# A change to a kernel

A Trainium2 kernel in raw Bass. Each change is traced through the code before it is run; then its result is given, and at the end why.

## The inputs

From the reference program:

~~~python
D_MODEL = 1024
BATCH = 1
SEQ = 512
DEPTH = 1
SSD_HEADDIM = 64
SSD_HEADS = 24
SSD_INNER = SSD_HEADS * SSD_HEADDIM
SSD_GROUPS = 4
SSD_STATE = 128
SSD_CONV = 5
SSD_CHUNK = 128
SSD_BC = 2 * SSD_GROUPS * SSD_STATE
XBC_DIM = SSD_INNER + SSD_BC
S5_GROUP = 16
S5_WIDTH = 768
S5_GROUPS = S5_WIDTH // S5_GROUP
S5_STATE = 64
N_BRANCHES = 2
IN_COLS = SSD_INNER + XBC_DIM + 2 * SSD_HEADS + S5_WIDTH + N_BRANCHES * D_MODEL
SPLITS = (SSD_INNER, SSD_INNER + XBC_DIM, SSD_INNER + XBC_DIM + 2 * SSD_HEADS,
          SSD_INNER + XBC_DIM + 2 * SSD_HEADS + S5_WIDTH)
N_EXPERTS = 16
EXPERT_FF = 2816
CAPACITY_FACTOR = 2
DEEPNORM_ALPHA = (2.0 * DEPTH) ** 0.25
DEEPNORM_BETA = (8.0 * DEPTH) ** -0.25
LN_EPS = 1e-5
RMS_EPS = 1e-5
F32 = jnp.float32
kernel_name = "hybrid_ssd_s5_ec_moe_deepnorm"
~~~

The reference program's inputs, by name, type and shape:

~~~text
x: float32 [1, 512, 1024]
w_in: float32 [1, 1024, 6960]
conv_w: float32 [1, 5, 2560]
conv_b: float32 [1, 2560]
ssd_a_log_f: float32 [1, 24]
ssd_a_log_b: float32 [1, 24]
ssd_dt_bias_f: float32 [1, 24]
ssd_dt_bias_b: float32 [1, 24]
ssd_d: float32 [1, 24]
ssd_norm_g: float32 [1, 1536]
w_out_ssd: float32 [1, 1536, 1024]
s5_a_re_f: float32 [1, 48, 64]
s5_a_im_f: float32 [1, 48, 64]
s5_log_step_f: float32 [1, 48]
s5_a_re_b: float32 [1, 48, 64]
s5_a_im_b: float32 [1, 48, 64]
s5_log_step_b: float32 [1, 48]
s5_b_re: float32 [1, 48, 64, 16]
s5_b_im: float32 [1, 48, 64, 16]
s5_c_re: float32 [1, 48, 16, 64]
s5_c_im: float32 [1, 48, 16, 64]
s5_d: float32 [1, 768]
w_glu_a: float32 [1, 768, 1024]
w_glu_b: float32 [1, 768, 1024]
w_o: float32 [1, 1024, 1024]
ln1_g: float32 [1, 1024]
ln1_b: float32 [1, 1024]
w_router: float32 [1, 1024, 16]
w_e1: float32 [1, 16, 1024, 2816]
w_e3: float32 [1, 16, 1024, 2816]
w_e2: float32 [1, 16, 2816, 1024]
ln2_g: float32 [1, 1024]
ln2_b: float32 [1, 1024]
~~~

## The kernel

This version passes the check below. Parts that the changes do not touch are left out, as marked.

~~~python
from contextlib import ExitStack
import numpy as np
import concourse.bass as bass
from concourse import mybir
F32 = mybir.dt.float32
ALU = mybir.AluOpType
ACT = mybir.ActivationFunctionType
AX = mybir.AxisListType
P = 128
D_MODEL, SEQ = 1024, 512
KT = D_MODEL // P
TT = SEQ // P
HEADS, HEADDIM, GROUPS = 24, 64, 4
HG = HEADS // GROUPS
GI = HG * HEADDIM
INNER = HEADS * HEADDIM
XBC = INNER + 2 * GROUPS * P
CONV = 5
S5_W, S5_K, S5_P = 768, 16, 64
S5_G = S5_W // S5_K
# ... lines 21 to 27 stand in the diff
COL_Z, COL_XBC = 0, INNER
COL_DT = COL_XBC + XBC
COL_U = COL_DT + 2 * HEADS
COL_GA = COL_U + S5_W
COL_GB = COL_GA + D_MODEL
EXPERTS, FF = 16, 2816
CAP = 2 * SEQ // EXPERTS
PAIRS = EXPERTS // 2
BANKS = [(512 * i, min(512, FF - 512 * i)) for i in range(6)]
# ... lines 37 to 40 left out
ALPHA = 2.0 ** 0.25
# ... lines 42 to 48 left out
class Space:
    def __init__(self, arena, at, end):
        self.arena, self.at, self.end = arena, at, end
    def take(self, *shape, parts=P):
        n = int(np.prod(shape))
        v = self.arena[0:parts, self.at:self.at + n]
        self.at += n
        assert self.at <= self.end, (self.at, self.end)
        if len(shape) > 1:
            names = "abcdef"[:len(shape)]
            v = v.rearrange(f"p ({' '.join(names)}) -> p {' '.join(names)}", **dict(zip(names, shape)))
        return v
class Steps:
    def __init__(self, eng, sem):
        self.eng, self.sem, self.n = eng, sem, 0
    def done(self, ins):
        ins.then_inc(self.sem, 1)
        self.n += 1
        return ins
    def wait(self):
        self.eng.wait_ge(self.sem, self.n)
    def link(self, ins):
        self.done(ins)
        self.wait()
def last(ap, n):
    s = list(ap.shape)
    return ap.unsqueeze(len(s)).to_broadcast(s + [n])
def mid2(ap, n):
    return ap.unsqueeze(2).to_broadcast([ap.shape[0], ap.shape[1], n, ap.shape[2]])
def first(ap, n):
    return ap.unsqueeze(1).to_broadcast([ap.shape[0], n, ap.shape[1]])
def weight_slices():
# ... lines 81 to 83 left out
    s += [("w_in", 0, KT, COL_XBC + 512 * i, 512) for i in range(XBC // 512)]
    s += [("w_in", 0, KT, COL_Z + GI * g, GI) for g in range(GROUPS)]
    for n in range(2):
        s += [("glu_b", 0, 6, 512 * n, 512), ("glu_a", 0, 6, 512 * n, 512),
              ("w_out", 0, 6, 512 * n, 512), ("w_out", 6, 6, 512 * n, 512)]
    s += [("w_o", 0, KT, 0, 512), ("w_o", 0, KT, 512, 512)]
# ... lines 90 to 98 stand in the diff
        at += n
        behind.append(max([v for v in range(u) if places[v] < at and places[v] + sizes[v] > places[u]], default=None))
    return places, behind
def encoder(nc, A, out):
    SL = weight_slices()
    GROUPS_E = expert_groups()
    group_at = {g: i for i, g in enumerate(GROUPS_E)}
    unit_size = [2 * FF if g[0] < 2 else BANKS[g[2]][1] // P * D_MODEL for g in GROUPS_E for e in range(2)]
# ... lines 107 to 113 left out
    NW = 2
# ... lines 115 to 119 left out
    toep_dram = nc.dram_tensor("toeplitz_scratch", (S5_W, (2 * T - 1) * S5_K), F32, kind="Internal").ap()
    with ExitStack() as ctx:
        WORDS = 57040
        arena = ctx.enter_context(nc.sbuf_tensor("arena", [P, WORDS], F32))
# ... lines 124 to 137 stand in the diff
        W0 = WORDS - NW * KT * 512
# ... lines 139 to 150 stand in the diff
        vbd = x_nat.rearrange("p a b -> p (a b)").rearrange("p (n g d r c) -> p n g d r c", n=2, g=QB, d=2, r=2)
        U = S.take(GP, NC)
        M = S.take(GP, P)
        vc = S.take(2, QB, 2, 2, (T + 1) * S5_K)
        wc = S.take(QB, 2, 2, T * S5_K)
# ... lines 156 to 164 left out
        eye2, d_diag, d_col = S.take(S5_K, parts=32), S.take(GP, S5_K, parts=32), S.take(GP, parts=32)
# ... lines 166 to 168 left out
        fine, coarse = S.take(2, 2 * GP, FINE), S.take(2, 2 * GP, NC // FINE)
        cos_t, sin_t = S.take(2, QB, NC), S.take(2, QB, NC)
        zr, zi, t1, t2, sr, si = (S.take(QB, NC) for _ in range(6))
        E = Space(arena, S.at, s5_end)
# ... lines 173 to 179 stand in the diff
        gstage = S.take(512)
        ang, ang_half = y5[:, 0:LEVELS * 2 * GP], gstage[:, 0:LEVELS * 2 * GP]
        Z_AHEAD = 2
        S = Space(arena, R.at, top)
        xs = S.take(TT, INNER)
# ... lines 185 to 197 left out
        S = Space(arena, S.at, top)
        dmat, uf, emat, gmat = S.take(HG, P), S.take(HG, P), S.take(HG, P), S.take(2, HG, P)
        S = Space(arena, S2.at - 4 * SEQ, top)
        rhs_f, rhs_b = S.take(HG, P), S.take(HG, P)
        S = Space(arena, late_at, top)
        small_at = S.at
# ... lines 204 to 212 stand in the diff
        sg = S.take(2, 2, TT, 512)
# ... lines 214 to 234 stand in the diff
        sin_done v_ready w_ready rot_angle rot_sin rot_ready gate_ps gate_copied g_stored sg_loaded bd_ready
        toep_ps toep_built toep_stored toep_loaded wT_ps wT_copied F_ps F_read par_ready conv_tap sel_built
        tab_ready X_ready y5_ps y5_copied y5_stored yT5_loaded ysT_ready slice_used dve_step act_step
        pool_step m_cleared maps_cleared xbc_ps xbc_raw conv_done silu_done nat_ps nat_copied z_ps z_silu
# ... lines 239 to 245 stand in the diff
        x_loaded = [sem(f"x_loaded_{i}") for i in range(TT)]
        slice_loaded = [sem(f"slice_loaded_{i}") for i in range(NW)]
# ... lines 248 to 251 left out
        for g in GROUPS_E:
            which, p, j = g
# ... lines 254 to 262 left out
        def _(sp):
# ... lines 264 to 278 left out
            def slices(i0, i1):
                for i in range(i0, i1):
# ... lines 281 to 283 left out
                    src = w_rows[name].rearrange("(k p) n -> p k n", p=P)[:, k0:k0 + nk, c0:c0 + w]
                    sp.dma_start(wring[:, i % NW, 0:nk, 0:w], src).then_inc(slice_loaded[i % NW], 16)
            def toeplitz_blocks(q):
                sp.wait_ge(s.toep_built, q + 1)
                sp.dma_start(toep_dram.rearrange("(g j) w -> j g w", j=2 * S5_K)[:, QB * q:QB * q + QB, :],
                             toep.rearrange("p g i k -> p g (i k)")).then_inc(s.toep_stored, 16)
                sp.wait_ge(s.toep_stored, 16 * (q + 1))
                for b in range(2):
                    for t in range(T):
                        r0 = b * T * S5_K + t * S5_K
                        src = toep_dram.rearrange("(g b j) w -> b j g w", b=2, j=S5_K)[
                            b, :, QB * q:QB * q + QB, (T - 1 - t) * S5_K:(2 * T - 1 - t) * S5_K]
                        sp.dma_start(M[r0:r0 + S5_K, QB * q:QB * q + QB, b * T * S5_K:(b + 1) * T * S5_K], src).then_inc(s.toep_loaded, 16)
            def y_to_dram(q):
                sp.wait_ge(s.y5_copied, q + 1)
                for b in range(2):
                    for t in range(T):
                        r0 = b * T * S5_K + t * S5_K
# ... lines 302 to 307 stand in the diff
                    r0 = b * T * S5_K + t * S5_K
                    sp.dma_start(U[r0:r0 + S5_K], u_dram.rearrange("(g b j) s c -> b s j g c", b=2, j=S5_K)[b, t]).then_inc(s.u_loaded, 16)
            slices(FIRST_GATE + 1, FIRST_GATE + 2)
            sp.wait_ge(s.m_cleared, 1)
# ... lines 312 to 321 left out
            sp.wait_ge(s.gate_ready, (GROUPS - 1) * TT)
            sp.wait_ge(s.y5_stored, 16 * 2 * T * NQ)
            sp.dma_start(ty5, y_dram.rearrange("(n p) t c -> p n (t c)", p=P)).then_inc(s.yT5_loaded, 16)
            slices(FIRST_MIX + 1, FIRST_MIX + 2)
            sp.wait_ge(s.yt_copied, 3 * GROUPS * TT)
            sp.wait_ge(s.g_stored, 16 * GATES)
            for half in range(2):
                for j in range(2):
                    sp.dma_start(sg[:, half, j], g_dram[2 * half + j]).then_inc(s.sg_loaded, 16)
            slices(FIRST_MIX + 2, len(SL))
            sp.wait_ge(s.mix_ps, 1)
# ... lines 333 to 339 stand in the diff
                which, p, j = GROUPS_E[u // 2]
# ... lines 341 to 349 stand in the diff
                sp.dma_start(arena[:, unit_place[u]:unit_place[u] + n_], src).then_inc(unit_loaded[u % LANDINGS], 16)
            for c in range(TT):
                sp.wait_ge(*((s.ln2_ready, c + 1) if c < TT - 1 else (s.ln2_last, 1)))
                sp.dma_start(out[0][P * c:P * c + P], acc[:, c, :]).then_inc(s.out_stored, 16)
            sp.wait_ge(s.out_stored, 16 * TT)
# ... lines 355 to 376 left out
        def _(pool):
# ... lines 378 to 380 left out
            for m, step, op in ((ident, 1, ALU.is_equal), (m_le, 1, ALU.is_ge), (m_gt, -1, ALU.is_gt), (m_ge, -1, ALU.is_ge), (m_lt, 1, ALU.is_gt)):
                pool.affine_select(out=m, in_=ones, pattern=[[step, P]], compare_op=op, fill=0.0, base=0,
                                   channel_multiplier=-step).then_inc(s.consts_ready, 1)
            pool.iota(chunk_no, pattern=[[1, NC]], base=0, channel_multiplier=0,
                      allow_small_or_imprecise_dtypes=True).then_inc(s.consts_ready, 1)
# ... lines 386 to 390 left out
            def rotated(out, x, y, ready=None):
# ... lines 392 to 405 left out
                else:
                    ins.then_inc(ready, 1)
                    n.wait()
# ... lines 409 to 418 left out
            def tables(q, d):
                gs = slice(GP * d + QB * q, GP * d + QB * q + QB)
                if q >= 1:
                    pool.wait_ge(s.X_ready, 2 * (q - 1) + d + 1)
# ... lines 423 to 428 stand in the diff
            for q in range(NQ):
                for d in range(2):
# ... lines 431 to 436 left out
            for i in range(GROUPS * TT):
# ... lines 438 to 443 left out
                pool.tensor_tensor(rhs_b, first(m_ge, HG), last(da[:, c, b], P), ALU.mult).then_inc(s.mats_ready, 1)
                if i == 0:
                    pool.wait_ge(s.silu_done, 20)
                if i >= 1:
                    pool.wait_ge(s.g_ready, i)
# ... lines 449 to 457 stand in the diff
                pool.tensor_tensor(acc[:, c, :], acc[:, c, :], lnrow[:, 1, :], ALU.add).then_inc(s.ln2_ready, 1)
        @block.scalar
        def _(act):
            n = Steps(act, s.act_step)
            def f(out, in_, func, **kw):
                return act.activation(out, in_, func, **kw)
            for d, side in enumerate("fb"):
                act.dma_start(par_raw[:, 3 * d, :], A["s5_a_re_" + side][0].rearrange("(g b) p -> g (b p)", b=2)).then_inc(s.params_loaded, 16)
                act.dma_start(par_raw[:, 3 * d + 1, :], A["s5_a_im_" + side][0].rearrange("(g b) p -> g (b p)", b=2)).then_inc(s.params_loaded, 16)
                act.dma_start(ls_raw[:, d, :], A["s5_log_step_" + side][0].rearrange("(g b) -> g b", b=2)).then_inc(s.params_loaded, 16)
            for r, name in enumerate(("s5_c_re", "s5_c_im")):
                for q in range(GP // 8):
                    for b in range(2):
                        act.dma_start(c_nat[:, q, r, b * S5_P:(b + 1) * S5_P],
# ... lines 472 to 478 stand in the diff
                act.dma_start(dt_bias[:, c], A["ssd_dt_bias_" + side][0].partition_broadcast(P)).then_inc(s.broadcasts_loaded, 16)
                act.dma_start(a_neg[:, c], A["ssd_a_log_" + side][0].partition_broadcast(P)).then_inc(s.broadcasts_loaded, 16)
            act.dma_start(d_row, A["ssd_d"][0].partition_broadcast(P)).then_inc(s.broadcasts_loaded, 16)
            for r, name in enumerate(("s5_b_re", "s5_b_im")):
                act.dma_start(b_raw[:, r], A[name][0].rearrange("(g b) p k -> (b p) g k", b=2)).then_inc(s.b_loaded, 16)
            act.wait_ge(s.par_ready, 1)
            f(small[:, 0], par[:, :, 2, :], ACT.Exp).then_inc(s.step_exp, 1)
            act.wait_ge(s.lr_ready, 1)
            f(small[:, 3], small[:, 1], ACT.Tanh, scale=0.5).then_inc(s.tanh_done, 1)
            act.wait_ge(s.theta_ready, 1)
            f(small[:, 5], small[:, 4], ACT.Sin)
            f(small[:, 6], small[:, 4], ACT.Sin, scale=0.5).then_inc(s.sin_done, 1)
            for c in range(S5_W // P):
                act.wait_ge(s.u_ps, c + 1)
                f(uT[:, c, :].rearrange("p (s c) -> p c s", s=T), ps[:, c % 2, :].rearrange("p (c s) -> p c s", s=T),
                  ACT.Copy).then_inc(s.u_copied, 1)
# ... lines 495 to 530 left out
                act.dma_start(g_dram[t // TT, :, t % TT, :], gstage).then_inc(s.g_stored, 16)
            act.wait_ge(s.maps_cleared, 3)
# ... lines 533 to 538 stand in the diff
            f(e_cs[:, :, 0:H], seg[:, 0], ACT.Exp)
            f(e_cs[:, :, H:2 * H], seg[:, 1], ACT.Exp)
            f(w_end[:, :, 0:H], seg[:, 2], ACT.Exp)
            f(w_end[:, :, H:2 * H], seg[:, 3], ACT.Exp)
            f(e_all, ps[:, 6, 0:8 * H].rearrange("p (c h) -> p c h", c=TT), ACT.Exp).then_inc(s.seg_exp, 1)
# ... lines 544 to 562 left out
            for b in range(XBC // 512 + 1):
# ... lines 564 to 570 left out
                for j in range(4):
                    i = 4 * (b - 1) + j
                    if 0 <= i < 16:
                        act.wait_ge(s.nat_ps, i + 1)
                        src = ps[:, 2 + i % 2, :].rearrange("p (c w) -> p c w", c=TT)
# ... lines 576 to 598 left out
            def y_copied(i):
                g, c = divmod(i, TT)
                act.wait_ge(s.yt_ps, i + 1)
                for j in range(3):
                    f(yT[:, 3 * g + j, P * c:P * c + P], ps[:, 1, P * j:P * (j + 1)], ACT.Copy,
                      scale=norm_g[:, 3 * g + j:3 * g + j + 1]).then_inc(s.yt_copied, 1)
# ... lines 605 to 608 left out
            for i in range(GROUPS * TT):
# ... lines 610 to 618 left out
                elif c == TT - 2:
                    act.wait_ge(s.yT5_loaded, 16)
                    for k in range(S5_W // P):
                        f(ysT[:, k, :].rearrange("p (c s) -> p c s", s=T), ty5[:, k, :].rearrange("p (s c) -> p c s", s=T),
                          ACT.Copy).then_inc(s.ysT_ready, 1)
# ... lines 624 to 632 left out
            def mix_transposed(c):
                for j in range(2):
                    act.wait_ge(s.mixT_ps, 2 * c + j + 1)
                    if c >= 2:
                        act.wait_ge(s.wo_ps, 2 * (c - 1))
                    f(mixT[:, c % 2, 4 * j:4 * j + 4, :].rearrange("p a b -> p (a b)"), ps[:, 2 * j, :], ACT.Copy).then_inc(s.mixT_copied, 1)
# ... lines 639 to 672 stand in the diff
                    f(hid[:, c0:c0 + w], ps[:, i, 0:w], ACT.Silu).then_inc(s.silu_half, 1)
            def hidden_columns(p, banks):
                for i in banks:
                    c0, w = BANKS[i]
                    act.wait_ge(s.hidT_ps, 6 * p + i + 1)
                    f(hid[:, c0:c0 + w], ps[:, i, 0:w], ACT.Copy).then_inc(s.hidT_copied, 1)
            def expert_rows(p):
                for j in range(2 if p + 1 < PAIRS else 1):
                    act.wait_ge(s.y_ps, 2 * p + j + 1)
# ... lines 682 to 691 stand in the diff
                    token_columns(p + 1)
                expert_rows(p)
            for c in range(TT):
                act.wait_ge(s.ln2_var, c + 1)
                f(mv[:, c, 2:3], mv[:, c, 1:2], ACT.Sqrt, bias=eps_col).then_inc(s.ln2_std, 1)
                if c < TT - 1:
                    act.wait_ge(s.ln2_rows, 2 * c + 2)
                    act.wait_ge(s.ln2_scale, c + 1)
                    f(acc[:, c, :], acc[:, c, :], ACT.Copy, scale=mv[:, c, 3:4]).then_inc(s.ln2_scaled, 1)
        @block.tensor
        def _(pe):
            def mm(out, lhsT, rhs, a, z):
                return pe.matmul(out, lhsT, rhs, start=a, stop=z)
# ... lines 705 to 724 left out
            def parameters_transposed():
                pe.wait_ge(s.params_loaded, 16 * PARAMS)
                pe.wait_ge(s.ls_filled, 1)
                for r in range(2):
                    for q in range(GP // 8):
                        pe.transpose(ps[:, 2 + r, P * q:P * q + P], c_nat[:, q, r, :], ident)
# ... lines 731 to 738 stand in the diff
                    w, i0 = slice_wait(), i
                if i == 1:
# ... lines 741 to 752 left out
            def gate(t, bank):
# ... lines 754 to 756 left out
                for k in range(KT):
                    r = mm(ps[:, bank, :], xT[:, k, P * c:P * c + P], gate_w[0][:, k, :], k == 0, k == KT - 1)
                r.then_inc(s.gate_ps, 1)
# ... lines 760 to 765 stand in the diff
                mm(ps[:, 5, 96 * i:96 * i + 96].rearrange("p (c h) -> p c h", c=TT), m, da[:, :, c0:c0 + H], True, True)
            mm(ps[:, 6, 0:8 * H].rearrange("p (c h) -> p c h", c=TT), ones, da, True, True).then_inc(s.seg_ps, 1)
            def toeplitz(q):
# ... lines 769 to 772 left out
                for d in range(2):
                    i0 = 0 if d == 0 else S5_K
                    for g in range(QB):
                        at = (d * QB + g) * 64
# ... lines 777 to 827 left out
            for b in range(XBC // 512 + 1):
# ... lines 829 to 839 left out
                for j in range(4):
                    i = 4 * (b - 1) + j
                    if 0 <= i < 16:
# ... lines 843 to 845 left out
                        src = xc[:, j, :] if i < 12 else bT[:, i - 12, :]
# ... lines 847 to 951 left out
            def mix_transposed(c):
# ... lines 953 to 955 left out
                else:
                    pe.wait_ge(s.mixT_copied, 2 * c)
                for j in range(2):
                    for k in range(4):
# ... lines 960 to 966 stand in the diff
                if c >= 2:
                    pe.wait_ge(s.wo_read, 2 * (c - 1))
                for j in range(2):
                    if c == 0:
# ... lines 971 to 1005 stand in the diff
                for e in range(2):
                    u = 2 * group_at[g] + e
# ... lines 1008 to 1027 stand in the diff
                            if k == 0 and which:
                                pe.wait_ge(s.silu_half, 6 * p + i + 1)
                            for e in range(2):
                                at = FF * (k % 2) + c0
                                r = mm(ps[64 * e:64 * e + 64, i, 0:n_], xin[:, k, 64 * e:64 * e + 64], w[e][:, at:at + n_], k == 0, k == KT - 1)
                            if k == KT - 1:
                                r.then_inc(s.up_ps, 1)
# ... lines 1035 to 1059 left out
            def scatter(p):
                for k in range(2 * TT):
# ... lines 1062 to 1066 left out
                    mm(ps[:, 6 + k % 2, :], selgT[:, c, :], ye[:, 512 * j:512 * j + 512], True, True).then_inc(s.sc_ps, 1)
            def gates_transposed(p):
                pe.wait_ge(s.sel_ready, p + 1)
                pe.wait_ge(s.hidT_copied, 6 * p + 3)
                for k in range(TT):
                    r = pe.transpose(ps[:, 2, P * k:P * k + P], selg[:, k].rearrange("p a b -> p (a b)"), ident)
                r.then_inc(s.selT_ps, 1)
# ... lines 1074 to 1082 stand in the diff
                up(p, 1)
                turn(p)
                if p:
# ... lines 1086 to 1090 left out
                else:
                    pe.wait_ge(s.hidT_copied, 6 * PAIRS)
# ... lines 1093 to 1103 left out
        def _(dve):
            n = Steps(dve, s.dve_step)
            tt, ts, stt = dve.tensor_tensor, dve.tensor_scalar, dve.scalar_tensor_tensor
# ... lines 1107 to 1125 left out
            def maps(q):
# ... lines 1127 to 1133 left out
                for d in range(2):
# ... lines 1135 to 1146 left out
                    else:
                        ins.then_inc(s.v_ready, 1)
                        n.wait()
# ... lines 1150 to 1155 left out
            dve.wait_ge(s.params_loaded, 16 * PARAMS)
            for d in range(2):
                r = dve.tensor_copy(par_raw[:, 3 * d + 2, :].rearrange("g (b p) -> g b p", b=2), last(ls_raw[:, d, :], S5_P))
            r.then_inc(s.ls_filled, 1)
            dve.wait_ge(s.vec_ps, 1)
            for r in range(2):
                n.done(dve.tensor_copy(c_map[:, r].rearrange("p g k -> p (g k)"), ps[:, 2 + r, 0:GP * S5_K]))
# ... lines 1163 to 1169 stand in the diff
            n.wait()
            n.done(tt(d_diag, first(eye2, GP), last(d_col, S5_K), ALU.mult))
            a_re, a_im = par[:, :, 0, :], par[:, :, 1, :]
# ... lines 1173 to 1355 left out
            for i in range(GROUPS * TT):
# ... lines 1357 to 1378 left out
                dve.tensor_tensor_reduce(out=y0, in0=ty[:, 3], in1=ty[:, 3], scale=1.0, scalar=0.0, op0=ALU.mult, op1=ALU.add,
                                         accum_out=rms[:, i % 2, 0:1]).then_inc(s.gate_ready, 1)
# ... lines 1381 to 1389 left out
            for hf in range(2):
# ... lines 1391 to 1398 left out
                for c in range(TT):
# ... lines 1400 to 1406 left out
                    tt(o, o, tmix, ALU.add).then_inc(s.mix_ready, 1)
            def moments(x, c, ready):
                for j in range(2):
                    n.done(dve.bn_stats(stats[:, j, :], x[:, 512 * j:512 * j + 512]))
                n.wait()
                dve.bn_aggr(mv[:, c, 0:2], stats).then_inc(ready, 1)
            def centred(x, out, c):
# ... lines 1414 to 1451 stand in the diff
                    dve.wait_ge(s.xin_ps, 2 * p)
                    dve.wait_ge(s.selT_ps, p)
                tt(sel, numbers, last(slotv[:, :, 2 * p:2 * p + 2], CAP), ALU.is_equal).then_inc(s.sel_built, 1)
                dve.wait_ge(s.sel_built, p + 1)
                tt(selg, sel, last(aff[:, :, 2 * p:2 * p + 2], CAP), ALU.mult).then_inc(s.sel_ready, 1)
            def hidden(p):
                for i, (c0, w) in enumerate(BANKS):
                    dve.wait_ge(s.silu_half, 6 * p + i + 1)
                    dve.wait_ge(s.up_ps, 12 * p + 6 + i + 1)
# ... lines 1461 to 1511 left out
~~~

## The check

Each version is built for the chip and then run in the instruction-level simulator with its race detector on. The run must end, and the outputs must be finite and agree with the reference within bounds. A version can fail by a data race, a semaphore race, a deadlock, NaN or inf, wrong values, a read of memory that it has not written, or a refusal by the build. The simulator fills memory that was never written with NaN and refuses most reads of bytes that still belong to an earlier tile.

## Change 1, to the kernel above

~~~diff
--- before.py
+++ after.py
@@ -21,7 +21,7 @@
 GP = S5_G // 2
 T = 4
 NC = SEQ // T
-PARAMS = 22
+PARAMS = 24
 QB = 4
 NQ = GP // QB
 FINE = 16
@@ -90,9 +90,13 @@
     return s
 def expert_groups():
     return [g for p in range(PAIRS) for g in [(w, p, j) for w in range(2) for j in range(ROW_BLOCKS)] + [(2, p, j) for j in range(BLOCKS)]]
-def ring_places(sizes, start, end):
+def ring_places(sizes, start, end, aside):
     at, places, behind = start, [], []
     for u, n in enumerate(sizes):
+        if u in aside:
+            places.append(aside[u])
+            behind.append(None)
+            continue
         if at + n > end:
             at = start
         places.append(at)
@@ -124,14 +128,14 @@
         ps = ctx.enter_context(nc.psum_tensor("ps", [P, 8, 512], F32))
         def sem(name):
             return ctx.enter_context(nc.semaphore(name))
-        C = Space(arena, 0, 2300)
+        C = Space(arena, 0, 2316)
         ident, eps_col = C.take(P), C.take(1)
         late_at = C.at
         m_le, m_gt, m_ge, m_lt, ones = (C.take(P) for _ in range(5))
         chunk_no = C.take(NC)
         conv_w, conv_b = C.take(XBC // P, CONV), C.take(XBC // P)
         dt_bias, a_neg = C.take(2 * HEADS), C.take(2 * HEADS)
-        d_row, norm_g = C.take(HEADS), C.take(INNER // P)
+        d_row, norm_g, ln1_cols = C.take(HEADS), C.take(INNER // P), C.take(2, KT)
         dtime = C.take(TT, 2 * HEADS)
         da, w_end, e_cs, e_all = (C.take(TT, 2 * HEADS) for _ in range(4))
         C0 = C.at
@@ -139,12 +143,13 @@
         wring = Space(arena, W0, WORDS).take(NW, KT, 512)
         R = Space(arena, C0, W0)
         xT = R.take(KT, SEQ)
-        top = W0 - KT * EXPERTS - S5_W // P * SEQ - INNER // P * SEQ
+        router_words = 2 * KT * EXPERTS + 2 * EXPERTS
+        top = W0 - router_words - S5_W // P * SEQ - INNER // P * SEQ
         H = Space(arena, top, W0)
         yT = H.take(INNER // P, SEQ)
         s5_end = H.at
         ysT = H.take(S5_W // P, SEQ)
-        w_r = H.take(KT, EXPERTS)
+        w_r, logit_rows = H.take(2, KT, EXPERTS), H.take(2, EXPERTS)
         uT = ysT
         S = Space(arena, R.at, s5_end)
         x_nat = S.take(TT, D_MODEL)
@@ -173,7 +178,7 @@
         b_raw, c_nat = E.take(2, GP, S5_K), E.take(GP // 8, 2, P)
         par_raw = E.take(6, P, parts=GP)
         ls_raw = E.take(2, 2, parts=GP)
-        vec_a, vec_b, vec_d = E.take(P, parts=120), E.take(P, parts=INNER // P), E.take(2 * S5_K, parts=GP)
+        vec_a, vec_b, vec_d = E.take(P, parts=120), E.take(P, parts=INNER // P + 2 * KT), E.take(2 * S5_K, parts=GP)
         rot_flat = [rot[:, r].rearrange("p l d g -> p (l d g)") for r in range(2)]
         X = S.take(2, 2, 2, QB, NC)
         y5 = S.take(QB * NC)
@@ -204,9 +209,10 @@
         mix = S.take(TT, D_MODEL)
         mixT = S.take(2, KT, P)
         mix_end = S.at
+        aside_at = S.at
         x_res = S.take(TT, D_MODEL)
+        lnrow = S.take(2, D_MODEL)
         h = S.take(TT, D_MODEL)
-        lnrow = S.take(2, D_MODEL)
         stats, mv = S.take(2, 6), S.take(TT, 4)
         hT = S.take(KT, P)
         ring_at = S.at
@@ -214,21 +220,27 @@
         sg_u = S.take(TT, 512)
         tmix = S.take(512)
         m_bank = ((0, 2, 3, 4), (1, 5, 6, 7))
+        def x_bank(c, j):
+            return 0 if c == TT - 1 and j else 1
         o_bank = ((3, 4), (6, 7))
         acc = x_res
-        unit_place, unit_behind = ring_places(unit_size, ring_at, WORDS)
+        ASIDE = 7
+        unit_place, unit_behind = ring_places(unit_size, ring_at, WORDS, {ASIDE: aside_at})
         S = Space(arena, small_at, mix_end)
         slot_no = S.take(CAP)
-        logit, ex_t = S.take(TT, EXPERTS), S.take(TT, EXPERTS)
-        sm = S.take(4, TT)
-        top8 = S.take(CAP // 8, 8, parts=EXPERTS)
         aff, slotv = S.take(TT, EXPERTS), S.take(TT, EXPERTS)
+        S3 = Space(arena, S.at, small_at + D_MODEL)
+        logit, ex_t = S3.take(TT, EXPERTS), S3.take(TT, EXPERTS)
+        sm = S3.take(3, TT)
+        top64 = S3.take(2, CAP, parts=EXPERTS)
+        threshold = S3.take(1, parts=EXPERTS)
+        work = S3.take(2 * P, parts=EXPERTS)
+        ones_l, m_le_l = S3.take(P), S3.take(P)
+        over = Space(arena, S3.at, mix_end).take(TT, 2, EXPERTS)
+        hid = S.take(FF)
         sel, selg = S.take(TT, 2, CAP), S.take(TT, 2, CAP)
         selgT = S.take(TT, P)
         xin = S.take(KT, P)
-        S3 = Space(arena, S.at, mix_end)
-        affT, work, cum = (S3.take(SEQ, parts=EXPERTS) for _ in range(3))
-        hid = S.take(FF)
         ye = hT.rearrange("p a b -> p (a b)")
         names = """b_loaded params_loaded broadcasts_loaded consts_ready xT_ps xT_copied vec_ps u_ps u_copied u_stored u_loaded
         dt_ps dt_abs dt_exp dt_ln da_ready seg_ps seg_exp ls_filled step_exp lr_ready tanh_done theta_ready
@@ -239,7 +251,8 @@
         xw_ready st_ps carried cb_ps segm_ps segm_exp mats_ready g_ready yd_ps y_read gate_ready rms_sqrt
         yn_ready yt_ps yt_copied mix_ps mix_sig mix_read glu_done mix_ready mixT_ps mixT_copied wo_ps wo_read
         var_ready std_ready h_ready xres_loaded ln_loaded hT_ps hT_copied wr_loaded logit_ps max_ready
-        rexp_done aff_ready affT_ps affT_copied slotT_ready slot_ps slots_ready sel_ready xin_ps xin_copied
+        rexp_done aff_ready affT_ps late_consts threshold_ready threshold_ps over_ready slot_ps wr_scaled rows_ps
+        sel_ready xin_ps xin_copied
         selT_ps selT_copied up_ps silu_half hid_ready hidT_ps hidT_copied y_ps ye_copied sc_ps acc_added group_used ln2_var
         ln2_std ln2_rows ln2_scale ln2_scaled ln2_ready ln2_last out_stored""".split()
         sems = {n: sem(n) for n in names}
@@ -302,6 +315,7 @@
                         dst = y_dram.rearrange("(g b k) t c -> b t k g c", b=2, k=S5_K)[b, t, :, QB * q:QB * q + QB, :]
                         sp.dma_start(dst, y5[r0:r0 + S5_K].rearrange("p (g c) -> p g c", g=QB)).then_inc(s.y5_stored, 16)
             slices(0, FIRST_GATE + 1)
+            sp.dma_start(w_r[:, 0], A["w_router"][0].rearrange("(k p) e -> p k e", p=P)).then_inc(s.wr_loaded, 16)
             sp.wait_ge(s.u_stored, 16 * (S5_W // P))
             for b in range(2):
                 for t in range(T):
@@ -333,7 +347,6 @@
             sp.dma_start(x_res, A["x"][0].rearrange("(t p) d -> p t d", p=P)).then_inc(s.xres_loaded, 16)
             for i, name in enumerate(("ln1_g", "ln1_b")):
                 sp.dma_start(lnrow[:, i, :], A[name][0].partition_broadcast(P)).then_inc(s.ln_loaded, 16)
-            sp.dma_start(w_r, A["w_router"][0].rearrange("(k p) e -> p k e", p=P)).then_inc(s.wr_loaded, 16)
             w_e = [A["w_e1"][0], A["w_e3"][0], A["w_e2"][0]]
             sp.wait_ge(s.mix_ready, 2 * TT)
             for u, n_ in enumerate(unit_size):
@@ -341,9 +354,11 @@
                 w = w_e[which][2 * p + u % 2]
                 rows = (256 * j, 2) if which < 2 else (BANKS[j][0], BANKS[j][1] // P)
                 src = w[rows[0]:rows[0] + P * rows[1]].rearrange("(p k) d -> p (k d)", k=rows[1])
-                if unit_place[u] + n_ > W0 - KT * EXPERTS and unit_behind[u] is None:
+                if u == ASIDE:
+                    sp.wait_ge(s.h_ready, TT)
+                elif unit_place[u] + n_ > W0 - router_words and unit_behind[u] is None:
                     sp.wait_ge(s.wo_ps, 2 * TT)
-                    sp.wait_ge(s.logit_ps, TT)
+                    sp.wait_ge(s.max_ready, TT)
                 freed = [v for v in (unit_behind[u], u - LANDINGS) if v is not None and v >= 0]
                 if freed:
                     sp.wait_ge(*group_released[GROUPS_E[max(freed) // 2]])
@@ -423,6 +438,10 @@
                 rotated([x[:, d].rearrange("p g (j i) -> p g j i", i=FINE) for x in (cos_t, sin_t)],
                         [mid2(fine[:, r, gs, :], NC // FINE) for r in range(2)],
                         [last(coarse[:, r, gs, :], FINE) for r in range(2)], s.tab_ready)
+            pool.wait_ge(s.par_ready, 1)
+            pool.wait_ge(s.wr_loaded, 16)
+            n.link(pool.tensor_tensor(w_r[:, 1], w_r[:, 0], last(ln1_cols[:, 1], EXPERTS), ALU.mult))
+            pool.tensor_tensor(w_r[:, 0], w_r[:, 0], last(ln1_cols[:, 0], EXPERTS), ALU.mult).then_inc(s.wr_scaled, 1)
             pool.wait_ge(s.rot_ready, 1)
             powers(fine, 0)
             powers(coarse, FINE.bit_length() - 1)
@@ -449,9 +468,12 @@
                 pool.tensor_tensor(uf, first(m_le, HG), last(dtime[:, c, f], P), ALU.mult)
                 n.link(pool.tensor_tensor(dmat, first(m_ge, HG), last(dtime[:, c, b], P), ALU.mult))
                 pool.tensor_tensor(dmat, dmat, uf, ALU.add).then_inc(s.mats_ready, 1)
-            pool.wait_ge(s.wo_ps, 2 * TT)
+            pool.wait_ge(s.mixT_ps, 2)
+            n.link(pool.memset(ones_l, 1.0))
+            pool.affine_select(out=m_le_l, in_=ones_l, pattern=[[1, P]], compare_op=ALU.is_ge, fill=0.0, base=0,
+                               channel_multiplier=-1).then_inc(s.late_consts, 1)
             pool.iota(slot_no, pattern=[[1, CAP]], base=1, channel_multiplier=0,
-                      allow_small_or_imprecise_dtypes=True).then_inc(s.slots_ready, 1)
+                      allow_small_or_imprecise_dtypes=True).then_inc(s.late_consts, 1)
             pool.wait_ge(s.ln_loaded, 64)
             for c in range(TT - 1):
                 pool.wait_ge(s.ln2_scaled, c + 1)
@@ -472,7 +494,10 @@
                                        A[name][0].rearrange("(g b) k p -> b g k p", b=2)[b, 8 * q:8 * q + 8]).then_inc(s.params_loaded, 16)
             act.dma_start(vec_a[0:100], A["conv_w"][0].rearrange("k (t p) -> (k t) p", p=P)).then_inc(s.params_loaded, 16)
             act.dma_start(vec_a[100:120], A["conv_b"][0].rearrange("(t p) -> t p", p=P)).then_inc(s.params_loaded, 16)
-            act.dma_start(vec_b, A["ssd_norm_g"][0].rearrange("(t p) -> t p", p=P)).then_inc(s.params_loaded, 16)
+            r0 = 0
+            for name, rows in (("ssd_norm_g", INNER // P), ("ln1_g", KT), ("ln1_b", KT)):
+                act.dma_start(vec_b[r0:r0 + rows], A[name][0].rearrange("(t p) -> t p", p=P)).then_inc(s.params_loaded, 16)
+                r0 += rows
             act.dma_start(vec_d, A["s5_d"][0].rearrange("(g j) -> g j", j=2 * S5_K)).then_inc(s.params_loaded, 16)
             for d, side in enumerate("fb"):
                 c = slice(d * HEADS, (d + 1) * HEADS)
@@ -533,6 +558,8 @@
             block_diagonal(0)
             for t in range(EARLY):
                 gate(t, t % 2)
+            act.wait_ge(s.rows_ps, 1)
+            n.done(f(logit_rows.rearrange("p r e -> p (r e)"), ps[:, 7, 0:2 * EXPERTS], ACT.Copy))
             act.wait_ge(s.seg_ps, 1)
             H = HEADS
             seg = ps[:, 5, 0:16 * H].rearrange("p (k c h) -> p k c h", k=4, c=TT)
@@ -639,34 +666,36 @@
             def deviation(c):
                 act.wait_ge(s.var_ready, c + 1)
                 f(mv[:, c, 2:3], mv[:, c, 1:2], ACT.Sqrt, bias=eps_col).then_inc(s.std_ready, 1)
-            def h_transposed(c):
+            def x_transposed(c):
                 for j in range(2):
                     act.wait_ge(s.hT_ps, 2 * c + j + 1)
                     if c >= 1:
                         act.wait_ge(s.logit_ps, c)
-                    f(hT[:, 4 * j:4 * j + 4, :].rearrange("p a b -> p (a b)"), ps[:, 1, :], ACT.Copy).then_inc(s.hT_copied, 1)
-            for c in range(TT + 3):
-                if 3 <= c:
-                    h_transposed(c - 3)
+                    f(hT[:, 4 * j:4 * j + 4, :].rearrange("p a b -> p (a b)"), ps[:, x_bank(c, j), :], ACT.Copy).then_inc(s.hT_copied, 1)
+            def exponents(c):
+                act.wait_ge(s.max_ready, c + 1)
+                f(ex_t[:, c, :], logit[:, c, :], ACT.Exp, scale=-1.0, bias=sm[:, 0, c:c + 1], accum_out=sm[:, 1, c:c + 1]).then_inc(s.rexp_done, 1)
+            for c in range(TT + 1):
                 if c < TT:
                     mix_transposed(c)
-                if 2 <= c < TT + 2:
-                    deviation(c - 2)
-            act.wait_ge(s.h_ready, TT)
-            for i, name in enumerate(("ln2_g", "ln2_b")):
-                act.dma_start(lnrow[:, i, :], A[name][0].partition_broadcast(P)).then_inc(s.ln_loaded, 16)
-            act.wait_ge(s.max_ready, 1)
-            for c in range(TT):
-                r = f(ex_t[:, c, :], logit[:, c, :], ACT.Exp, bias=sm[:, 1, c:c + 1], accum_out=sm[:, 2, c:c + 1])
-            r.then_inc(s.rexp_done, 1)
-            act.wait_ge(s.affT_ps, 1)
-            f(affT, ps[0:EXPERTS, 3, :], ACT.Copy).then_inc(s.affT_copied, 1)
-            act.wait_ge(s.slot_ps, 1)
-            f(slotv, ps[:, 4, 0:TT * EXPERTS].rearrange("p (c e) -> p c e", c=TT), ACT.Copy).then_inc(s.slots_ready, 1)
+                if c >= 2:
+                    x_transposed(c - 2)
+                    exponents(c - 2)
+                if c >= 1:
+                    deviation(c - 1)
+            x_transposed(TT - 1)
+            exponents(TT - 1)
             def token_columns(p):
                 for j in range(2):
                     act.wait_ge(s.xin_ps, 2 * p + j + 1)
                     f(xin[:, 4 * j:4 * j + 4, :].rearrange("p a b -> p (a b)"), ps[:, j, :], ACT.Copy).then_inc(s.xin_copied, 1)
+            def first_token_columns():
+                act.wait_ge(s.xin_ps, 1)
+                f(xin[:, 0:2, :].rearrange("p a b -> p (a b)"), ps[:, 6, 0:2 * P], ACT.Copy).then_inc(s.xin_copied, 1)
+                act.wait_ge(s.xin_ps, 2)
+                n.done(f(xin[:, 2:4, :].rearrange("p a b -> p (a b)"), ps[:, 6, 2 * P:], ACT.Copy))
+                n.wait()
+                f(xin[:, 4:8, :].rearrange("p a b -> p (a b)"), ps[:, 7, :], ACT.Copy).then_inc(s.xin_copied, 1)
             def gated(p):
                 for i, (c0, w) in enumerate(BANKS):
                     act.wait_ge(s.up_ps, 12 * p + i + 1)
@@ -682,10 +711,14 @@
                     if p >= 1:
                         act.wait_ge(s.sc_ps, 2 * TT * p)
                     f(ye[:, 512 * j:512 * j + 512], ps[:, 6 + j, :], ACT.Copy).then_inc(s.ye_copied, 1)
-            token_columns(0)
+            first_token_columns()
             for p in range(PAIRS):
                 gated(p)
                 hidden_columns(p, range(6))
+                if p == 0:
+                    act.wait_ge(s.up_ps, 12)
+                    for i, name in enumerate(("ln2_g", "ln2_b")):
+                        act.dma_start(lnrow[:, i, :], A[name][0].partition_broadcast(P)).then_inc(s.ln_loaded, 16)
                 act.wait_ge(s.selT_ps, p + 1)
                 f(selgT.rearrange("p a b -> p (a b)"), ps[:, 2, :], ACT.Copy).then_inc(s.selT_copied, 1)
                 if p + 1 < PAIRS:
@@ -731,8 +764,8 @@
                 for i in range(6):
                     pe.transpose(ps[:, 4, GP * i:GP * i + GP], par_raw[:, i, :], ident[0:GP, 0:GP])
                 pe.transpose(ps[:, 4, 144:264], vec_a, ident[0:120, 0:120])
-                pe.transpose(ps[:, 4, 264:276], vec_b, ident[0:12, 0:12])
-                pe.transpose(ps[0:2 * S5_K, 4, 276:300], vec_d, ident[0:GP, 0:GP]).then_inc(s.vec_ps, 1)
+                pe.transpose(ps[:, 4, 264:292], vec_b, ident[0:28, 0:28])
+                pe.transpose(ps[0:2 * S5_K, 4, 292:316], vec_d, ident[0:GP, 0:GP]).then_inc(s.vec_ps, 1)
             pe.wait_ge(s.xT_copied, KT)
             for i in range(S5_W // P):
                 if i in U_SLICES:
@@ -760,6 +793,10 @@
             pe.wait_ge(s.u_copied, 6)
             for t in range(2):
                 gate(t, t % 2)
+            pe.wait_ge(s.wr_scaled, 1)
+            for k in range(KT):
+                r = mm(ps[:, 7, 0:2 * EXPERTS].rearrange("p (r e) -> p r e", r=2), ones, w_r[:, :, k, :], k == 0, k == KT - 1)
+            r.then_inc(s.rows_ps, 1)
             pe.wait_ge(s.da_ready, 1)
             H = HEADS
             for i, (m, c0) in enumerate(((m_le, 0), (m_ge, H), (m_gt, 0), (m_lt, H))):
@@ -960,7 +997,7 @@
                         kk = 4 * j + k
                         r = pe.transpose(ps[:, 2 * j, P * k:P * k + P], mix[:, c, P * kk:P * kk + P], ident)
                     r.then_inc(s.mixT_ps, 1)
-            def out_product(c):
+            def out_product(c, between, late):
                 pe.wait_ge(s.mixT_copied, 2 * (c + 1))
                 if c == 1:
                     pe.wait_ge(s.mix_read, 4 * TT)
@@ -971,35 +1008,60 @@
                         w_o.append(slice_wait())
                     for k in range(KT):
                         r = mm(ps[:, o_bank[c % 2][j], :], mixT[:, c % 2, k, :], w_o[j][:, k, :], k == 0, k == KT - 1)
+                        if c and j and k == 3:
+                            late(c - 1)
                     r.then_inc(s.wo_ps, 1)
+                    if c and not j:
+                        between(c - 1)
+            def x_transposed(c, j):
+                pe.wait_ge(s.wo_read, 2 * c + j + 1)
+                if 2 * c + j >= 1:
+                    pe.wait_ge(s.hT_copied, 2 * c + (j if x_bank(c, j) else 0))
+                if not x_bank(c, j):
+                    pe.wait_ge(s.mixT_copied, 2 * TT)
+                for k in range(4):
+                    kk = 4 * j + k
+                    r = pe.transpose(ps[:, x_bank(c, j), P * k:P * k + P], x_res[:, c, P * kk:P * kk + P], ident)
+                r.then_inc(s.hT_ps, 1)
             def router(c):
-                pe.wait_ge(s.h_ready, c + 1)
-                for j in range(2):
-                    if 2 * c + j >= 1:
-                        pe.wait_ge(s.hT_copied, 2 * c + j)
-                    for k in range(4):
-                        kk = 4 * j + k
-                        r = pe.transpose(ps[:, 1, P * k:P * k + P], h[:, c, P * kk:P * kk + P], ident)
-                    r.then_inc(s.hT_ps, 1)
-                pe.wait_ge(s.hT_copied, 2 * (c + 1))
-                pe.wait_ge(s.wr_loaded, 16)
                 for k in range(KT):
-                    r = mm(ps[:, 5, EXPERTS * c:EXPERTS * c + EXPERTS], hT[:, k, :], w_r[:, k, :], k == 0, k == KT - 1)
+                    if k % 4 == 0:
+                        pe.wait_ge(s.hT_copied, 2 * c + k // 4 + 1)
+                    r = mm(ps[:, 5, EXPERTS * c:EXPERTS * c + EXPERTS], hT[:, k, :], w_r[:, 0, k, :], k == 0, k == KT - 1)
                 r.then_inc(s.logit_ps, 1)
-            for c in range(TT + 3):
-                if 3 <= c:
-                    router(c - 3)
+            def affinities_transposed(c):
+                pe.wait_ge(s.aff_ready, c + 1)
+                if c == 0:
+                    pe.wait_ge(s.mixT_copied, 2 * TT)
+                pe.transpose(ps[0:EXPERTS, 2, P * c:P * c + P], aff[:, c, :], ident).then_inc(s.affT_ps, 1)
+            def between(c):
+                if c == TT - 2:
+                    affinities_transposed(0)
+                    affinities_transposed(1)
+                x_transposed(c, 1)
+            for c in range(TT + 1):
                 if c < TT:
                     mix_transposed(c)
-                if 1 <= c <= TT:
-                    out_product(c - 1)
-            pe.wait_ge(s.aff_ready, 1)
+                if c >= 2:
+                    x_transposed(c - 2, 0)
+                if c >= 1:
+                    out_product(c - 1, between, router)
+            x_transposed(TT - 1, 0)
+            x_transposed(TT - 1, 1)
+            router(TT - 1)
+            affinities_transposed(2)
+            affinities_transposed(3)
+            pe.wait_ge(s.threshold_ready, 1)
+            pe.wait_ge(s.max_ready, TT)
+            pe.transpose(ps[:, 5, 0:EXPERTS], threshold.to_broadcast([EXPERTS, P]), ident[0:EXPERTS, 0:EXPERTS]).then_inc(s.threshold_ps, 1)
+            pe.wait_ge(s.late_consts, 2)
+            pe.wait_ge(s.over_ready, 2)
+            counts = ps[:, 3, 0:TT * 2 * EXPERTS].rearrange("p (c o e) -> p c o e", c=TT, o=2)
+            mm(counts, m_le_l, over, True, False)
+            for c in range(1, TT):
+                mm(counts[:, c:], ones_l, over[:, 0:TT - c], False, False)
             for c in range(TT):
-                r = pe.transpose(ps[0:EXPERTS, 3, P * c:P * c + P], aff[:, c, :], ident)
-            r.then_inc(s.affT_ps, 1)
-            pe.wait_ge(s.slotT_ready, 1)
-            for c in range(TT):
-                r = pe.transpose(ps[:, 4, EXPERTS * c:EXPERTS * c + EXPERTS], cum[:, P * c:P * c + P], ident[0:EXPERTS, 0:EXPERTS])
+                r = mm(counts[:, :, 1, :], ones_l, first(over[:, c, 0, :], TT), False, c == TT - 1)
             r.then_inc(s.slot_ps, 1)
             def weights(g):
                 pair = []
@@ -1008,20 +1070,32 @@
                     pe.wait_ge(unit_loaded[u % LANDINGS], 16 * (u // LANDINGS + 1))
                     pair.append(arena[:, unit_place[u]:unit_place[u] + unit_size[u]])
                 return pair
+            def gathered(o, kk):
+                cols = [h[:, c, 256 * (kk // 2):256 * (kk // 2) + 256].rearrange("q (p t) -> q t p", t=2)[:, kk % 2, :] for c in range(TT)]
+                for c in range(TT):
+                    r = mm(o, cols[c], sel[:, c].rearrange("p a b -> p (a b)"), c == 0, c == TT - 1)
+                return r
+            def first_gather(blocks):
+                for kk in blocks:
+                    if kk == 0:
+                        pe.wait_ge(s.sel_built, 1)
+                        pe.wait_ge(s.h_ready, TT)
+                        pe.wait_ge(s.wo_read, 2 * TT)
+                    r = gathered(ps[:, 6 + kk // 4, P * (kk % 4):P * (kk % 4) + P], kk)
+                    if kk == 1 or kk == KT - 1:
+                        r.then_inc(s.xin_ps, 1)
             def gather(p):
                 pe.wait_ge(s.sel_built, p + 1)
                 for j in range(2):
-                    if p >= 1:
-                        pe.wait_ge(s.hidT_copied, 6 * (p - 1) + j + 1)
+                    pe.wait_ge(s.hidT_copied, 6 * (p - 1) + j + 1)
                     for k in range(4):
-                        for c in range(TT):
-                            kk = 4 * j + k
-                            cols = h[:, c, 256 * (kk // 2):256 * (kk // 2) + 256].rearrange("q (p t) -> q t p", t=2)
-                            r = mm(ps[:, j, P * k:P * k + P], cols[:, kk % 2, :],
-                                   sel[:, c].rearrange("p a b -> p (a b)"), c == 0, c == TT - 1)
+                        r = gathered(ps[:, j, P * k:P * k + P], 4 * j + k)
                     r.then_inc(s.xin_ps, 1)
             def up(p, which):
                 for j in range(ROW_BLOCKS):
+                    if p == 0 and which == 0 and j == 1:
+                        first_gather(range(3, KT))
+                        pe.wait_ge(s.xin_copied, 2)
                     w = weights((which, p, j))
                     for k in (2 * j, 2 * j + 1):
                         for i, (c0, n_) in enumerate(BANKS):
@@ -1074,9 +1148,9 @@
             def sums_so_far(c):
                 for j in range(2):
                     mm(ps[:, 2 * c + j, :], ident, acc[:, c, 512 * j:512 * j + 512], True, False)
-            gather(0)
+            first_gather(range(3))
             for p in range(PAIRS):
-                pe.wait_ge(s.xin_copied, 2 * p + 2)
+                pe.wait_ge(s.xin_copied, 2 * p + 2 if p else 1)
                 if p:
                     pe.wait_ge(s.selT_copied, p)
                 up(p, 0)
@@ -1163,7 +1237,8 @@
             n.done(dve.tensor_copy(conv_w, ps[:, 4, 144:244].rearrange("p (k t) -> p t k", k=CONV)))
             n.done(dve.tensor_copy(conv_b, ps[:, 4, 244:264]))
             n.done(dve.tensor_copy(norm_g, ps[:, 4, 264:276]))
-            n.done(dve.tensor_copy(d_col, ps[0:32, 4, 276:300]))
+            n.done(dve.tensor_copy(d_col, ps[0:32, 4, 292:316]))
+            n.done(dve.tensor_copy(ln1_cols.rearrange("p a b -> p (a b)"), ps[:, 4, 276:292]))
             n.done(tt(eye2, ident[0:32, 0:16], ident[0:32, 16:32], ALU.add))
             dve.tensor_copy(par.rearrange("p a b c -> p (a b c)"), ps[:, 4, 0:6 * GP]).then_inc(s.par_ready, 1)
             dve.wait_ge(s.par_ready, 1)
@@ -1414,38 +1489,67 @@
                 n.link(stt(out, x, mv[:, c, 0:1], lnrow[:, 0, :], ALU.subtract, ALU.mult))
             def normed(out, c):
                 return stt(out, out, mv[:, c, 3:4], lnrow[:, 1, :], ALU.mult, ALU.add)
+            def residual(c, j):
+                dve.wait_ge(s.wo_ps, 2 * c + j + 1)
+                stt(x_res[:, c, 512 * j:512 * j + 512], x_res[:, c, 512 * j:512 * j + 512], ALPHA,
+                    ps[:, o_bank[c % 2][j], :], ALU.mult, ALU.add).then_inc(s.wo_read, 1)
+            def logits(c):
+                lg = logit[:, c, :]
+                dve.wait_ge(s.logit_ps, c + 1)
+                n.link(stt(lg, logit_rows[:, 0, :], mv[:, c, 0:1], ps[:, 5, EXPERTS * c:EXPERTS * c + EXPERTS], ALU.mult, ALU.subtract))
+                n.link(stt(lg, lg, mv[:, c, 3:4], logit_rows[:, 1, :], ALU.mult, ALU.subtract))
+                dve.tensor_reduce(sm[:, 0, c:c + 1], lg, AX.X, ALU.min).then_inc(s.max_ready, 1)
+            def affinities(c):
+                dve.wait_ge(s.rexp_done, c + 1)
+                n.link(dve.reciprocal(sm[:, 2, c:c + 1], sm[:, 1, c:c + 1]))
+                ts(aff[:, c, :], ex_t[:, c, :], sm[:, 2, c:c + 1], None, ALU.mult).then_inc(s.aff_ready, 1)
+            def greatest(i):
+                dve.wait_ge(s.affT_ps, 2 * i + 2)
+                src = ps[0:EXPERTS, 2, 256 * i:256 * i + 256]
+                for r in range(CAP // 8):
+                    best = top64[:, i, 8 * r:8 * r + 8]
+                    n.link(dve.max(best, src))
+                    if r + 1 < CAP // 8:
+                        n.link(dve.match_replace(work, best, src, -1.0))
+                        src = work
+            def deviation_inverse(c):
+                dve.wait_ge(s.std_ready, c + 1)
+                n.link(dve.reciprocal(mv[:, c, 3:4], mv[:, c, 2:3]))
             dve.wait_ge(s.xres_loaded, 16)
             dve.wait_ge(s.ln_loaded, 32)
+            n.wait()
             for c in range(TT):
-                for j in range(2):
-                    dve.wait_ge(s.wo_ps, 2 * c + j + 1)
-                    r = stt(x_res[:, c, 512 * j:512 * j + 512], x_res[:, c, 512 * j:512 * j + 512], ALPHA,
-                            ps[:, o_bank[c % 2][j], :], ALU.mult, ALU.add)
-                    r.then_inc(s.wo_read, 1)
+                residual(c, 0)
+                if c == TT - 1:
+                    greatest(0)
+                if c >= 1:
+                    logits(c - 1)
+                    affinities(c - 1)
+                residual(c, 1)
                 dve.wait_ge(s.wo_read, 2 * c + 2)
                 moments(x_res[:, c, :], c, s.var_ready)
                 dve.wait_ge(s.var_ready, c + 1)
+                deviation_inverse(c)
+                if c == TT - 1:
+                    logits(c)
                 centred(x_res[:, c, :], h[:, c, :], c)
-                dve.wait_ge(s.std_ready, c + 1)
-                n.link(dve.reciprocal(mv[:, c, 3:4], mv[:, c, 2:3]))
-                normed(h[:, c, :], c).then_inc(s.h_ready, 1)
-            dve.wait_ge(s.logit_ps, TT)
-            lg = ps[:, 5, 0:TT * EXPERTS].rearrange("p (c e) -> p c e", c=TT)
-            n.done(dve.tensor_copy(logit, lg))
-            n.link(dve.tensor_reduce(sm[:, 0, :], lg, AX.X, ALU.max))
-            ts(sm[:, 1, :], sm[:, 0, :], -1.0, None, ALU.mult).then_inc(s.max_ready, 1)
-            dve.wait_ge(s.rexp_done, 1)
-            n.link(dve.reciprocal(sm[:, 3, :], sm[:, 2, :]))
-            tt(aff, ex_t, last(sm[:, 3, :], EXPERTS), ALU.mult).then_inc(s.aff_ready, 1)
-            dve.wait_ge(s.affT_copied, 1)
-            for r in range(CAP // 8):
-                src = affT if r == 0 else work
-                n.link(dve.max(top8[:, r, :], src))
-                n.link(dve.match_replace(work, top8[:, r, :], src, -1.0))
-            n.link(tt(affT, affT, work, ALU.not_equal))
-            n.link(dve.tensor_tensor_scan(work, affT, affT, 0.0, ALU.add, ALU.bypass))
-            tt(cum, work, affT, ALU.mult).then_inc(s.slotT_ready, 1)
-            dve.wait_ge(s.slots_ready, 2)
+                if c < TT - 1:
+                    normed(h[:, c, :], c).then_inc(s.h_ready, 1)
+            affinities(TT - 1)
+            greatest(1)
+            n.link(tt(top64[:, 0], top64[:, 0], top64[:, 1, ::-1], ALU.max))
+            dve.tensor_reduce(threshold, top64[:, 0], AX.X, ALU.min).then_inc(s.threshold_ready, 1)
+            dve.wait_ge(s.threshold_ps, 1)
+            limit = first(ps[:, 5, 0:EXPERTS], TT)
+            tt(over[:, :, 0, :], aff, limit, ALU.is_gt).then_inc(s.over_ready, 1)
+            tt(over[:, :, 1, :], aff, limit, ALU.is_equal).then_inc(s.over_ready, 1)
+            normed(h[:, TT - 1, :], TT - 1).then_inc(s.h_ready, 1)
+            dve.wait_ge(s.slot_ps, 1)
+            dve.wait_ge(s.over_ready, 2)
+            counts = ps[:, 3, 0:TT * 2 * EXPERTS].rearrange("p (c o e) -> p c o e", c=TT, o=2)
+            n.link(tt(over, over, counts, ALU.mult))
+            n.link(tt(slotv, over[:, :, 0, :], over[:, :, 1, :], ALU.add))
+            dve.wait_ge(s.late_consts, 2)
             def selection(p):
                 numbers = slot_no.unsqueeze(1).unsqueeze(1).to_broadcast([P, TT, 2, CAP])
                 if p >= 1:
~~~

### Trace

1. Hunks in order.
- PARAMS goes 22 to 24; vec_b gains 16 rows (ln1_g, ln1_b); C grows by 16 for ln1_cols.
- ring_places puts unit 7 at aside_at, where x_res starts; SP waits h_ready TT for it.
- H: w_r becomes (2, KT, EXPERTS), plus logit_rows; the w_r load moves early.
- lnrow moves before h; x_bank picks bank 0 or 1.
- The mix region is re-laid: S3 (logit, ex_t, sm, top64, threshold, work, ones_l, m_le_l), over, hid.
- New semaphores: late_consts, threshold_ready, threshold_ps, over_ready, wr_scaled, rows_ps.
- Pool scales w_r and builds late constants after mixT_ps 2.
- ACT copies logit_rows from bank 7, runs x_transposed and exponents, copies the first xin from banks 6 and 7, loads ln2 rows later.
- PE: vec transposes shifted, row sums into bank 7, router on x_res, banks 2, 5, 3, first_gather.
- DVE: logits from bank 5 per chunk, top 64, threshold, over, slotv.

2. Parameters. One vec_b DMA becomes three, so 22 + 2 = 24 matches. Bank 4 columns: 264:276 norm_g, 276:292 ln1_cols, 292:316 d_col, as DVE reads them. DVE copies ln1_cols before the copy that raises par_ready; the Trainium skill (PSUM) states VectorE's queue is strict FIFO. Pool waits `par_ready, 1` and `wr_loaded, 16` before reading.

3. w_r and bank 7. Pool writes w_r[:,1] from w_r[:,0], links, then scales w_r[:,0] in place and raises wr_scaled; PE waits for it. ACT waits rows_ps 1 and copies 32 columns to logit_rows. Next users of bank 7 are in lines left out.

4. Space. S3 starts at small_at + 64 + 128 = +192 and takes 64+64+12+128+1+256+128+128 = 781, ending at +973, below +1024, so inside mix[:,0]. over spans 973 to 1101, into mix chunk 1. Pool writes ones_l after mixT_ps 2, when both transpose groups of chunk 0 have finished. over is written after threshold_ps, after all mix transposes. The late S total is 192+2816+512+512+512+1024 = 5568 words against 4096+2048 = 6144. It fits.

5. Unit 7 aside. Its size is 2·FF = 5632 words if ROW_BLOCKS is 4; x_res plus lnrow is 4096 + 2048 = 6144. The load waits h_ready 4, raised by the last normed, the last DVE reader of ln1 rows. PE's reads of x_res finished before logit_ps 4, which logits(3) awaited earlier on DVE. The ln2 load waits up_ps 12, after all of w1 and w3 of pair 0, which holds unit 7. The first write of acc is in lines left out.

6. PE order. Trip c=2: mix_transposed(2), x_transposed(0,0), out_product(1): j=0 matmuls, between(0) = x_transposed(0,1), then j=1 with router(0) at k=3, then k=4..7, then wo_ps reaches 4. Trip c=3 gives router(1) inside out_product(2), wo_ps 6. Trip c=4 gives affinities_transposed(0),(1), x_transposed(2,1) and router(2) inside out_product(3). router's start=True clears bits of bank 5 only; the open group sits in bank 4 or 7, so its accumulation survives.

7. Deadlock? affinities_transposed(1) needs aff_ready 2, from DVE trip c=2: residual(2,0) needs wo_ps 5, logits(1) needs logit_ps 2, both raised earlier. rexp_done 2 comes from ACT trip c=3, after mix_transposed(3) (mixT_ps 8, wo_ps 4) and x_transposed(1) (hT_ps 4, logit_ps 1), all available. greatest(0) needs wo_ps 7 and affT_ps 2, raised just before. deviation(c) needs var_ready c+1, after residual(c,1). No cycle appears in the printed waits.

8. Bank 5: can router(c+1) write while DVE logits(c) reads? The Trainium skill (PSUM) states two engines on one bank and quadrant collide even at disjoint columns. router(1) waits hT_copied 3, then 4. ACT's x_transposed(1) is in trip c=3. Before it on ACT, trip c=2 holds exponents(0), which waits `max_ready, 1`. max_ready 1 comes from the tensor_reduce after two linked instructions, the first being the bank 5 read. So hT_copied 3 follows logits(0). Likewise exponents(1) precedes x_transposed(2), and exponents(2) precedes x_transposed(3). The threshold transpose waits `max_ready, TT`. The chain closes it.

9. Bank 1 and bank 0. x_transposed(c,j) waits hT_copied 2c+j; for (3,1) in bank 0 it waits 6 and mixT_copied 8, freeing bank 0. mix_transposed uses banks 0 and 2 only. hT overwrite on ACT waits logit_ps c. x_res reads wait wo_read 2c+j+1.

10. Bank 2. affinities 0 and 1 wait mixT_copied 8. greatest(0) reads columns 0:256 in DVE trip c=3, before logits(2) and affinities(2). affinities_transposed(2) waits aff_ready 3, raised after that linked read. greatest(1) waits affT_ps 4. Both directions are ordered.

11. DVE neighbours. affinities(3) follows centred(3). The two `over` compares read aff[:,3], written before threshold_ps through affT_ps 4. normed(3) follows a linked centred. `over *= counts` waits over_ready 2 and slot_ps 1. top64[:,0] max with reversed top64[:,1]: both SBUF inputs start at partition 0; a negative step builds as an access pattern as far as the Trainium skill (VectorE: DVE Perf Modes) allows step ±1. The minimum of the merged half is the 64th largest.

12. Early mix-region writes. logit, ex_t, sm and aff lie in mix chunk 0; logits(0) follows logit_ps 1, after those transposes. sm row 1 is written by accum_out and read after rexp_done. exp(-lg + min lg), with lg the negated logit: (row0·mean − ps)·rstd − row1 = −logit. The softmax is right.

13. Bank 3 counts. The last reader is residual(2,0), long before over_ready. The first matmul has start and covers all 128 columns; the later ones add earlier-chunk totals, and the tie column adds the total of greater entries. Slots: greater tokens get ranks 1..n, ties n+rank, and those above 64 match no slot number. Outputs with 3-D strided patterns and a broadcast moving operand, plus the broadcast transpose input of threshold, are new operand forms; the builder's handling is not printed.

14. first_gather. Blocks 0..2 go into bank 6 after wo_read 8; xin_ps 1 is raised at kk=1. ACT then reads `ps[:, 6, 0:2 * P]` after `xin_ps, 1`. PE goes straight on to kk=2, four matmuls into `ps[:, 6, 256:384]`, with no wait between. ACT's read of bank 6 and PE's write of kk=2 into bank 6 are unordered: the `xin_copied, 1` wait comes only after first_gather(range(3)) returns. All 128 partitions are shared. By the rule cited in step 8, disjoint columns do not help. Block 3 comes later, after xin_copied 1, and is safe.

15. Remainder. ACT's second copy waits xin_ps 2; xin_copied totals 2 per pair as before. up(0,0) j=0 uses xin blocks 0 and 1 only, covered by xin_copied 1.

16. Weighing. Counts, space and values close. The unordered pair in step 14 exists on every schedule: an ACT read and a TensorE write in bank 6. The forecast is a bank conflict reported as a data race; a refusal of the new operand forms is the lesser possibility, and a pass follows only if the detector tracks bytes rather than banks.

Verdict before the run: it fails with a data race (chance of passing: 30 in 100).

### Result

The version failed with a data race.

~~~text
PsumBankConflict: PSUM bank conflict (core 0): Activation READ(ps) and the earlier PE WRITE(ps) both use PSUM bank 6, partitions 0-31, and nothing orders them: the earlier instruction is PE instruction #1677 and engine Activation is only synchronized with PE instructions through #1673.
Prior Instruction I-4381 :  PE Matmult out=[dt.float32@ps_set+3328:[[4096, 128], [1, 128]]] in=[dt.float32@arena_set+3521:[[57040, 128], [1, 128]], dt.float32@arena_set+15745:[[57040, 128], [2, 128]]] start_tensor_calc=False stop_tensor_calc=True tile_size=(128, 128) tile_position=(0, 0) 
Current Instruction I-1910 : ACT Activation wait:S[xin_ps]>=1 out=[dt.float32@arena_set+4673:[[57040, 128], [1, 256]]] in=[dt.float32@ps_set+3072:[[4096, 128], [1, 256]], 0, 1, 0] func=ActivationFunctionType.Copy  update:S[xin_copied]++1
~~~

## Trying a fix

Step 14 found this fault. ACT's I-1910 reads `ps+3072`, bank 6, after `xin_ps` 1, raised by PE at `kk == 1`, #1673. I-4381, #1677, closes block `kk` 2 at `ps+3328` in that bank. The increment must follow block 2, which PE writes before its `xin_copied` 1 wait anyway.

~~~diff
--- before.py
+++ after.py
@@ -1083,5 +1083,5 @@
                         pe.wait_ge(s.wo_read, 2 * TT)
                     r = gathered(ps[:, 6 + kk // 4, P * (kk % 4):P * (kk % 4) + P], kk)
-                    if kk == 1 or kk == KT - 1:
+                    if kk == 2 or kk == KT - 1:
                         r.then_inc(s.xin_ps, 1)
             def gather(p):
~~~

With the increment on block 2, `first_gather(range(3))` has written all its bank 6 columns before ACT's first copy reads. Block 3 follows PE's `xin_copied` 1 wait, and later copies wait `xin_ps` 2. The total of `xin_ps` stays 2, and PE waits for nothing between blocks 1 and 2, so no deadlock is added. The main risk is a hidden fault after this point: the first write of `acc` over unit 7 is in lines left out. Chance of passing: 85 in 100.

The patched version passed the check.

The pass confirms the cause: the read of bank 6 now follows block 2. The patch cures the fault and was not run on a chip. It gives up the overlap of ACT's first copy with block 2's matmuls. "The increment must follow block 2" is too strong: `first_gather(range(2))`, with `range(2, KT)` for the later call, would put block 2 behind PE's existing wait on `xin_copied`; that was not run.

## Why change 1 failed

The rule is the one cited in step 8: two engines on one bank and quadrant collide even at disjoint columns. Before the change, `gather` was protected because it raised `xin_ps` only after a whole bank was filled and then moved to the other bank.

By the same page, a chip would be harmed where the two accesses overlap in time: a collision error and wrong read data (not run).

The trace in hindsight. Step 14 decided it, and it holds: it named the ACT read of bank 6 and the unordered matmuls of block 2.

The failing run settles step 16's doubt: the detector works by bank and quadrant. The patched version keeps the broadcast and strided operands of step 13 and the reversed slice of step 11, so the build accepts them; the simulator pass shows nothing about the chip. Steps 3 and 5 rested on left-out lines (other users of bank 7, `ROW_BLOCKS`, the first write of `acc`). Step 11 leaned on a perf-mode condition for the legality of a negative step.

To carry over. When a change signals a partly filled PSUM bank early so that another engine can start copying, check which bank the very next matmuls write. They need another bank, or quadrants of that bank that the copy does not read, or a wait on the copy, or the signal has to come after them, since disjoint columns of one bank and quadrant still collide.
